# A change to a kernel

A Trainium2 kernel in Tile. Each change is traced through the code before it is run; then its result is given, and at the end why.

## The inputs

From the reference program:

~~~python
D_MODEL = 1024
BATCH = 1
SEQ = 256
DEPTH = 1
DEC_BATCH = 1
DEC_SEQ = 32
PAST_LEN = 256
CHUNK = 64
A_HEADS = 4
A_HEAD_DIM = 256
A_WIDTH = A_HEADS * A_HEAD_DIM
B_HEADS = 8
B_HEAD_DIM = 128
B_WIDTH = B_HEADS * B_HEAD_DIM
IDX_HEADS = 8
IDX_DIM = 64
TOPK_MAX = 256
Q_BLOCK = 16
N_BUCKETS = 32
MAX_DISTANCE = 128
LN_EPS = 1e-5
HEAD_NORM_EPS = 1e-6
DN_ALPHA = (2 * DEPTH) ** 0.25
DN_BETA = (8 * DEPTH) ** -0.25
COL_SIZES = (A_WIDTH, A_WIDTH, A_WIDTH, A_WIDTH, A_WIDTH, A_HEADS, A_HEADS,
             B_WIDTH, B_WIDTH, B_WIDTH, B_WIDTH, IDX_HEADS * IDX_DIM, IDX_DIM, IDX_HEADS,
             D_MODEL, D_MODEL)
IN_COLS = sum(COL_SIZES)
kernel_name = 'hybrid_mlstm_dsa_stream_step'
_drawn_inputs = setup_inputs
def setup_inputs(seed: int = 0) -> dict:
    key = jax.random.key(seed)
    ks = jax.random.split(key, 20)
    nrm = lambda i, shape: jax.random.normal(ks[i], shape, jnp.float32)
    return {
        'x_prompt': nrm(0, (BATCH, SEQ, D_MODEL)),
        'x_sample': nrm(1, (DEC_BATCH, DEC_SEQ, D_MODEL)),
        'cache_k': nrm(2, (DEC_BATCH, PAST_LEN, B_HEADS, B_HEAD_DIM)),
        'cache_v': nrm(3, (DEC_BATCH, PAST_LEN, B_HEADS, B_HEAD_DIM)),
        'cache_idx_k': nrm(4, (DEC_BATCH, PAST_LEN, IDX_DIM)),
        'state_C': nrm(5, (DEC_BATCH, A_HEADS, A_HEAD_DIM, A_HEAD_DIM)) * 0.1,
        'state_n': nrm(6, (DEC_BATCH, A_HEADS, A_HEAD_DIM)) * 0.5,
        'state_m': nrm(7, (DEC_BATCH, A_HEADS)),
        'w_in': nrm(8, (D_MODEL, IN_COLS)) * (D_MODEL ** -0.5),
        'b_gates': jnp.concatenate([0.1 * nrm(9, (A_HEADS,)),
                                    jnp.linspace(3.0, 6.0, A_HEADS, dtype=jnp.float32) + 0.01 * nrm(10, (A_HEADS,))]),
        'a_norm_g': 1.0 + 0.01 * nrm(11, (A_WIDTH,)),
        'w_out_a': nrm(12, (A_WIDTH, D_MODEL)) * (A_WIDTH ** -0.5) * DN_BETA,
        'w_out_b': nrm(13, (B_WIDTH, D_MODEL)) * (B_WIDTH ** -0.5) * DN_BETA,
        'w_o': nrm(14, (D_MODEL, D_MODEL)) * (D_MODEL ** -0.5) * DN_BETA,
        'rel_bias': 0.2 * nrm(15, (N_BUCKETS, B_HEADS)),
        'ln_g': 1.0 + 0.01 * nrm(16, (D_MODEL,)),
        'ln_b': 0.01 * nrm(17, (D_MODEL,)),
    }
def setup_inputs(seed=0):
    import zlib
    import numpy as np
    out = dict(_drawn_inputs(seed))
    spreads = {}
    factors = {'cache_k': 4.35,
     'cache_v': 3.473,
     'cache_idx_k': 3.929,
     'a_norm_g': 8.0,
     'w_out_b': 2.891,
     'rel_bias': 8.0,
     'ln_g': 5.714,
     'ln_b': 5.743}
    for name, (base, spread) in spreads.items():
        noise = np.random.default_rng([zlib.crc32(name.encode()), seed]).standard_normal(out[name].shape)
        drawn = base * np.exp(spread * noise) if base else spread * noise
        out[name] = __import__('jax').numpy.asarray(drawn.astype(out[name].dtype))
    for name, factor in factors.items():
        out[name] = (out[name] * factor).astype(out[name].dtype)
    return out
~~~

## The kernel

This version passes the check below. Parts that the changes do not touch are left out, as marked.

~~~python
from collections import defaultdict
from contextlib import ExitStack
import numpy as np
import concourse.bass as bass
import concourse.tile as tile
from concourse import mybir
from concourse._compat import with_exitstack
F32 = mybir.dt.float32
F32R = mybir.dt.float32r
BF = mybir.dt.bfloat16
AF = mybir.ActivationFunctionType
OP = mybir.AluOpType
AX = mybir.AxisListType
PSUM = bass.MemoryType.PSUM
DRAM = bass.MemoryType.DRAM
D = 1024
TP = 256
TS = 32
T = TP + TS
KT = D // 128
AH, AD = 4, 256
BH, BD = 8, 128
IH, ID = 8, 64
CHUNK = 64
WARM = 15
MID = 4
FIRST = 5
LATE = 5
CROW = 272
LEAD = T + 128 * FIRST
CALM = 8
PAST = 256
ALPHA = 2.0 ** 0.25
LN_EPS = 1e-5
HEAD_EPS = 1e-6
NREL = 416
REL0 = 287
RUNS = (8, 12, 16, 23, 32, 46, 64, 91)
MASK = -1e30
NOT_ADMISSIBLE = -3.0e38
TAKEN = -3.39e38
TAKEN_LIMIT = -3.2e38
SIZES = [("qa", 1024), ("ka", 1024), ("va", 1024), ("oa", 1024), ("za", 1024), ("ia", 4), ("fa", 4),
         ("qb", 1024), ("kb", 1024), ("vb", 1024), ("zb", 1024), ("qi", 512), ("ki", 64), ("wi", 8),
         ("ga", 1024), ("gb", 1024)]
START = {}
_o = 0
for _n, _s in SIZES:
    START[_n] = _o
    _o += _s
def tile_order():
    order = [("sm", 0)] + [("qi", j) for j in range(4)]
    for h in range(BH):
        order += [("qb", h), ("kb", h)]
        if h == 3:
            order += [("vb", j) for j in range(8)]
    for h in range(AH):
        for n in ("qa", "ka"):
            order += [(n, 2 * h), (n, 2 * h + 1)]
    order += [("va", j) for j in range(8)]
    order += [("zb", j) for j in range(8)]
    for h in range(AH):
        for j in (2 * h, 2 * h + 1):
            order += [("oa", j), ("za", j)]
    for j in range(8):
        order += [("gb", j), ("wb", j)]
    for j in range(8):
        order += [("ga", j), ("wa", j)]
    order += [("wo", k) for k in range(KT)]
    return order
ORDER = tile_order()
NT = len(ORDER)
POS = {t: i for i, t in enumerate(ORDER)}
def ap_of(t, offset, dims):
    return bass.AP(tensor=t.tensor, offset=t.offset + offset, ap=dims)
@with_exitstack
def body(ctx, tc, a, o):
    nc = tc.nc
    pe, act, dve, pool, sp = nc.tensor, nc.scalar, nc.vector, nc.gpsimd, nc.sync
    P = ctx.enter_context(tc.tile_pool(name="keep", bufs=1))
    ps = ctx.enter_context(tc.tile_pool(name="ps", bufs=1, space=PSUM))
    dr = ctx.enter_context(tc.tile_pool(name="dr", bufs=1, space=DRAM))
    ctx.enter_context(tc.manual_schedule())
    def sb(name, shape, dt=F32, tag=None, bufs=1):
        return P.tile(shape, dt, name=name, tag=tag or name, bufs=bufs)
    def bank(name, n=512):
        return ps.tile([128, 512], F32, name=name, tag="side", bufs=6)
    jobs = defaultdict(list)
    procs = []
    def at(slot, fn, *args):
        jobs[slot].append((fn, args))
    def start(slot, gen):
        at(slot, procs.append, gen)
    quads = tuple(slice(32 * i, 32 * i + 32) for i in range(4))
    def carry(out, turned, rows):
        for i in rows:
            for k in range(4):
                pool.tensor_copy(out(quads[k], quads[i]), turned(quads[i], quads[k]))
    store, lazy, masked = {}, {}, []
    stage = {}
    split = {}
    high = set()
    loaded = set()
    def load_tile(t):
        if t >= NT or t in loaded:
            return
        loaded.add(t)
        stage[t] = sb(f"wst{t}", [128, KT * 128], tag="wst", bufs=8)
        sp.dma_start(stage[t], a["w"][:, t - FIRST])
    def pair(name):
        if name == NT - 1:
            own = sb("wown", [128, 2, KT * 128], F32R, tag="a1")
            return own[:, 0], own[:, 1]
        return (sb(f"wh{name}", [128, KT * 128], F32R, tag="wh", bufs=4),
                sb(f"wl{name}", [128, KT * 128], F32R, tag="wl", bufs=4))
    def split_hi(t):
        if t >= NT or t in high:
            return
        load_tile(t)
        split[t] = pair(t)
        act.copy(split[t][0], stage[t])
        high.add(t)
    def split_lo(t):
        if t >= NT:
            return
        wh, wl = split[t]
        dve.tensor_tensor(wl, stage[t], wh.bitcast(F32), OP.subtract)
    xh = sb("xh", [128, KT, T], F32R)
    xl = sb("xl", [128, KT, T], F32R)
    wp = bank("warm_p")
    ones = nc.const_aps.tensor(1.0, (128, 256), BF)
    def keep_warm(n):
        for _ in range(n):
            pe.matmul(wp[:, :256], lhsT=ones[:, :128], rhs=ones, start=True, stop=True)
    keep_warm(WARM)
    early = sb("early", [128, 2064], tag="v1l")
    bms = early[:, 512:1088].rearrange("p (g t) -> p g t", g=2)
    kiT = early[:, 1088:1376]
    cki = early[:, 1376:1632]
    early2 = sb("early2", [8, NREL + 40], tag="vaT")
    rtab, rbt = early2[:, 0:NREL], early2[:, NREL:]
    lead = [sb(f"wst_k{k}", [128, KT * 128], tag="wst", bufs=8) for k in range(KT)]
    cut = T + 128
    mid = cut + 256
    sp.dma_start(lead[0][:, 0:cut], a["first"][:, 0, 0:cut])
    act.dma_start(lead[0][:, cut:mid], a["first"][:, 0, cut:mid])
    act.dma_start(lead[0][:, mid:LEAD], a["first"][:, 0, mid:])
    sp.dma_start(lead[1][:, 0:T], a["first"][:, 1, 0:T])
    sp.dma_start(lead[1][:, T:LEAD], a["first"][:, 1, T:])
    for k in range(2, KT):
        sp.dma_start(lead[k][:, 0:LEAD], a["first"][:, k])
    whf = sb("whf", [128, 256], F32R, tag="a1")
    leads = []
    for k in range(KT):
        raw = lead[k]
        act.copy(xh[:, k], raw[:, 0:T])
        dve.tensor_tensor(xl[:, k], raw[:, 0:T], xh[:, k].bitcast(F32), OP.subtract)
        if k == 0:
            leads.append(([raw[:, T:LEAD]], None))
            continue
        wh, wl = pair(f"_k{k}")
        c = 256 if k == 1 else 0
        if c:
            dve.tensor_copy(whf, raw[:, T:T + c])
        act.copy(wh[:, c:LEAD - T], raw[:, T + c:LEAD])
        for part, cols in ((whf, slice(0, c)), (wh, slice(c, LEAD - T))):
            if cols.stop:
                own = slice(T + cols.start, T + cols.stop)
                dve.tensor_tensor(wl[:, cols], raw[:, own], part[:, cols].bitcast(F32), OP.subtract)
        leads.append(([whf, wh] if c else [wh], wl))
    for t in range(FIRST, FIRST + 3):
        load_tile(t)
    cst = sb("cst", [128, TS + 12])
    sp.dma_start(cst, a["cst"])
    smask, small, bz, ang = cst[:, 0:TS], cst[0:4, TS:TS + 3], cst[:, TS + 3:TS + 4], cst[:, TS + 4:TS + 12]
    load_tile(FIRST + 3)
    sp.dma_start(rbt, a["rel_bias"])
    load_tile(FIRST + 4)
    sp.dma_start(cki, ap_of(a["cache_idx_k"], 0, [[0, 2], [PAST, 64], [1, PAST]]))
    def bias_table():
        r = rtab
        row = dr.tile([8, 384], F32, name="rrow")
        rows = dr.tile([8, 320], F32, name="rrows")
        scr = dr.tile([128, 8, 384], F32, name="rscr")
        scs = dr.tile([TS, 8, 320], F32, name="rscs")
        pool.tensor_copy(r[:, REL0 - 7:REL0 + 1], rbt[:, 32:40])
        pool.tensor_copy(r[:, REL0 + 1:REL0 + 8], rbt[:, 17:24])
        for i, n in enumerate(RUNS):
            end = RUNS[i + 1] if i < 7 else 288
            pool.tensor_copy(r[:, REL0 - end + 1:REL0 - n + 1], rbt[:, 8 + i:9 + i].to_broadcast([8, end - n]))
            end = min(end, 129)
            pool.tensor_copy(r[:, REL0 + n:REL0 + end], rbt[:, 24 + i:25 + i].to_broadcast([8, end - n]))
            if i == 3:
                yield
        yield
        sp.dma_start(row, r[:, REL0 - 255:REL0 + 129])
        sp.dma_start(rows, r[:, 0:320])
        yield
        yield
        for c in range(0, 128, 64):
            sp.dma_start(scr[c:c + 64], ap_of(row, 0, [[0, 64], [1, 8 * 384]]))
            yield
        sp.dma_start(scs, ap_of(rows, 0, [[0, TS], [1, 8 * 320]]))
        yield
        yield
        yield
        bm = sb("bm", [128, 8, 384], tag="a5")
        store["bm"] = bm
        sp.dma_start(bm[:, :, 0:256], ap_of(scr, 127, [[8 * 384 - 1, 128], [384, 8], [1, 256]]))
        yield
        for i in range(4):
            sp.dma_start(bms[32 * i:32 * i + 32],
                         ap_of(scs, i * 320 + 31, [[8 * 320 - 1, TS], [4 * 320, 2], [1, T]]))
        yield
        yield
        pool.tensor_copy(bm[:, :, 256:384], bm[:, :, 128:256])
    start(8, bias_table())
    wn = sb("wn", [128, 8])
    wp0 = sb("wp0", [128, 4])
    ws = sb("ws", [128, 2])
    gnat = sb("gnat", [128, 2, 3, 4])
    gns = sb("gns", [128, 3])
    wms = sb("wms", [128, TS])
    decb = sb("decb", [128, 4])
    qscale = sb("qscale", [128, 4, TS])
    wsb = sb("wsb", [128, 4, TS])
    wmat = sb("wmat", [128, 4, 384])
    def evac_small(p):
        sm = early[:, 1632:1920]
        store["sm"] = sm
        act.copy(sm, p[:, :T])
        at(cur[0] + 1, small_parts)
    def small_parts():
        sm = store["sm"]
        act.copy(kiT[0:64], sm[0:64])
        dve.tensor_copy(kiT[64:128], sm[0:64])
        act.copy(kih, kiT[:, :TP])
        dve.tensor_tensor(kil, kiT[:, :TP], kih.bitcast(F32), OP.subtract)
        at(cur[0] + 3, sample_keys)
        gt = sb("gt", [4, 7, T], tag="stC")
        ig = gt[:, 0]
        store["gt"] = gt
        store["ig"] = ig
        act.activation(ig, sm[64:68], AF.Identity, bias=small[:, 0:1])
        start(cur[0] + 1, gates())
        procs.append(index_weights())
        at(cur[0] + 3, lambda: sp.dma_start(o["idx_k"], kiT[0:64]))
    def sample_keys():
        for c, keys in ((slice(0, PAST), cki), (slice(PAST, T), kiT[:, TP:T])):
            act.copy(ksh[:, c], keys)
            dve.tensor_tensor(ksl[:, c], keys, ksh[:, c].bitcast(F32), OP.subtract)
    def index_weights():
        store["rows"] = dr.tile([36, T], F32, name="rwi")
        sp.dma_start(store["rows"], store["sm"][64:100])
        rows = store["rows"][4:12]
        yield
        sp.dma_start(wn, ap_of(rows, 128, [[1, 128], [T, 8], [1, 1]]))
        for e in range(2):
            sp.dma_start(wp0[64 * e:64 * e + 64], ap_of(rows, e * T + 64, [[1, 64], [2 * T, 4], [1, 1]]))
        yield
        for i in range(4):
            sp.dma_start(ws[32 * i:32 * i + 32], ap_of(rows, 2 * i * T + TP, [[1, TS], [T, 2], [1, 1]]))
        c8 = float(np.float32(IH ** -0.5))
        for w in (wn, wp0):
            dve.tensor_scalar(w, w, c8, ID ** -0.5, op0=OP.mult, op1=OP.mult)
        yield
        dve.tensor_scalar(ws, ws, c8, ID ** -0.5, op0=OP.mult, op1=OP.mult)
    def gates():
        ig = store["ig"]
        t = [store["gt"][:, 2 + i] for i in range(4)]
        ones = store["gt"][:, 6]
        pool.memset(store["gt"][:, 5:7], 1.0)
        g9 = sb("g9", [128, 5, 9])
        z, e, f, q, r = (g9[:, i] for i in range(5))
        yield
        sp.dma_start(z, ap_of(store["rows"], 32 * T, [[9, 128], [1, 9]]))
        yield
        yield
        dve.tensor_scalar(z, z, bz, None, op0=OP.add)
        dve.scalar_tensor_tensor(f, z, -1.0, z, op0=OP.mult, op1=OP.max)
        yield
        act.activation(e, f, AF.Exp, scale=-1.0)
        yield
        dve.tensor_scalar(f, e, 2.0, None, op0=OP.add)
        dve.reciprocal(f, f)
        dve.tensor_mul(f, f, e)
        dve.tensor_mul(q, f, f)
        dve.tensor_scalar(r, q, 1.0 / 17.0, None, op0=OP.mult)
        yield
        for k in range(7, 0, -1):
            dve.scalar_tensor_tensor(r, r, 1.0 / (2 * k + 1), q, op0=OP.add, op1=OP.mult)
        yield
        dve.scalar_tensor_tensor(r, r, 1.0, f, op0=OP.add, op1=OP.mult)
        dve.tensor_scalar(z, z, 0.0, None, op0=OP.min)
        dve.scalar_tensor_tensor(z, r, -2.0, z, op0=OP.mult, op1=OP.add)
        lrow = dr.tile([128, 9], F32, name="rlf")
        sp.dma_start(lrow, z)
        yield
        yield
        lf = t[1]
        sp.dma_start(lf, ap_of(lrow, 0, [[T, 4], [1, T]]))
        yield
        yield
        b, m = t[0], t[2]
        dve.tensor_tensor_scan(b[:, :TP], ones[:, :TP], lf[:, :TP], 0.0, op0=OP.mult, op1=OP.add)
        dve.tensor_tensor_scan(b[:, TP:], ones[:, TP:], lf[:, TP:], 0.0, op0=OP.mult, op1=OP.add)
        yield
        dve.tensor_tensor_scan(m[:, :TP], lf[:, :TP], ig[:, :TP], 0.0, op0=OP.add, op1=OP.max)
        dve.tensor_tensor_scan(m[:, TP:], lf[:, TP:], ig[:, TP:], small[:, 2:3], op0=OP.add, op1=OP.max)
        yield
        gt = store["gt"]
        g, emn, wst, u, tail = (gt[:, i] for i in (0, 1, 2, 3, 5))
        ums, dec = tail[:, 0:TS], tail[:, TS:TS + 1]
        dve.tensor_sub(g, ig, b)
        dve.tensor_sub(u, b, m)
        dve.tensor_scalar(ums, u[:, TP:], small[:, 2:3], None, op0=OP.add)
        m_out = sb("m_out", [4, 2])
        dve.tensor_copy(m_out[:, 0:1], m[:, TP - 1:TP])
        dve.tensor_copy(m_out[:, 1:2], m[:, T - 1:T])
        at(cur[0] + 3, lambda: sp.dma_start(o["m"], m_out))
        yield
        act.activation(emn, m, AF.Exp, scale=-1.0)
# ... lines 323 to 327 left out
        rows = dr.tile([6, 4, T], F32, name="rgate")
# ... lines 329 to 332 left out
        for bl in range(2):
            sp.dma_start(gnat[:, bl].rearrange("p q h -> p (q h)"), ap_of(rows, 128 * bl, [[1, 128], [T, 12], [1, 1]]))
        yield
        for q in range(3):
            sp.dma_start(gns[:, q:q + 1], ap_of(rows, 4 * q * T + TP, [[T, 4], [1, TS], [1, 1]]))
        sp.dma_start(wms, ap_of(rows, 12 * T + TP, [[T, 4], [0, TS], [1, TS]]))
        yield
        sp.dma_start(qscale, ap_of(rows, 20 * T, [[0, 128], [T, 4], [1, TS]]))
        sp.dma_start(wsb, ap_of(rows, 8 * T + TP, [[0, 128], [T, 4], [1, TS]]))
        sp.dma_start(decb, ap_of(rows, 20 * T + TS, [[0, 128], [T, 4], [1, 1]]))
        sp.dma_start(wmat[:, :, 0:256], ap_of(rows, 12 * T, [[0, 128], [T, 4], [1, TP]]))
        yield
        yield
# ... lines 346 to 362 left out
    def evac_qi(j, p):
        half = (slice(0, 64), slice(64, 128))
        parts = [(e, slice(t0, t1), slice(c, c + t1 - t0))
                 for e, t0, t1, c in ((0, 64, 128, 128), (0, 128, 256, 0), (1, 64, 256, 192))]
        for e, new, c in parts:
            act.copy(qst[half[e], j, c], p[half[e], new])
        for e in range(2):
            act.copy(qis[half[e], e, j], p[half[e], TP:T])
        for e, new, c in parts:
            own, other = half[e], half[1 - e]
            dve.tensor_tensor(qst[other, j, c], p[own, new], qst[own, j, c].bitcast(F32), OP.subtract)
        for e in range(2):
            own, other = half[e], half[1 - e]
            dve.tensor_tensor(qis[other, e, j], p[own, TP:T], qis[own, e, j].bitcast(F32), OP.subtract)
    def index():
# ... lines 378 to 380 left out
        for j in range(IH // 2):
            p = [bank(f"ix{j}{e}") for e in range(2)]
            both = p[1][:, 256:384]
            pe.matmul(both, lhsT=qst[:, j, 128:256].bitcast(F32), rhs=kiT[:, 0:128], start=True, stop=True)
            for e in range(2):
                for k in (kih, kil):
                    pe.matmul(p[e][:, 0:256], lhsT=qst[:, j, 256 * e:256 * e + 128], rhs=k, start=(k is kih), stop=(k is kil))
            for e in range(2):
                h = 2 * j + e
# ... lines 390 to 392 left out
                for c, w in ((slice(0, 256), wn[:, h:h + 1]), (slice(256, 384), wp0[:, j:j + 1]))[:1 + e]:
                    if j == 0 and (e == 0 or c.start):
                        dve.tensor_scalar(acc[:, c], r[:, c], w, None, op0=OP.mult)
                    else:
                        dve.scalar_tensor_tensor(acc[:, c], r[:, c], w, acc[:, c], op0=OP.mult, op1=OP.add)
            yield
            if j == 1:
                q = [bank(f"ixs{par}") for par in range(2)]
                for par in range(2):
                    for k in (ksh, ksl):
                        pe.matmul(q[par][:, :T], lhsT=qis[:, par].rearrange("p i t -> p (i t)"), rhs=k,
                                  start=(k is ksh), stop=(k is ksl))
                for par in range(2):
                    dve.tensor_scalar(srel[par], q[par][:, :T], 0.0, ws[:, par:par + 1], op0=OP.max, op1=OP.mult)
                dve.tensor_tensor(srel[0], srel[0], srel[1], OP.add)
            if j == 2:
                act.copy(accs[0:64], srel[0][64:128])
                pool.tensor_tensor(accs[0:64], accs[0:64], srel[0][0:64], OP.add)
            if j == 3:
                act.copy(srel[1][0:32], accs[32:64])
                pool.tensor_tensor(accs[0:32], accs[0:32], srel[1][0:32], OP.add)
            yield
        for i in range(1, 4):
            act.copy(accs[32 * i:32 * i + 32], accs[0:32])
        odd = sb("odd", [128, 384], tag="lg", bufs=3)
        dve.tensor_copy(odd[64:128, 0:128], acc[0:64, 256:384])
# ... lines 419 to 421 left out
        for r in range(9):
# ... lines 423 to 430 left out
            yield
        bm = store["bm"]
        dve.memset(acc[0:64, 256:256 + 64], TAKEN)
        dve.memset(acc[0:64, 256 + 64:384], NOT_ADMISSIBLE)
# ... lines 435 to 441 left out
        for h in range(0, 8, 2):
            dve.tensor_tensor(bm[:, h:h + 2], bm[:, h:h + 2], mk[:, None, :].to_broadcast([128, 2, 384]), OP.add)
            masked.extend((h, h + 1))
            yield
    qbT = sb("qbT", [128, 8, T], tag="a1")
    kbT = sb("kbT", [128, 8, T], tag="a2")
    vn = sb("vn", [128, 2, D], tag="a6")
# ... lines 449 to 451 left out
    def load_cache_k():
        lazy["ckT"] = sb("ckT", [128, 8, PAST], tag="a4")
        sp.dma_start(lazy["ckT"], a["cache_k"])
# ... lines 455 to 457 left out
    def two_parts(name, src, hi_tag, lo_tag, bufs=1):
        hi, lo = (sb(f"{name}{n}", list(src.shape), F32R, tag=t, bufs=bufs) for n, t in (("h", hi_tag), ("l", lo_tag)))
        act.copy(hi, src)
        dve.tensor_tensor(lo, src, hi.bitcast(F32), OP.subtract)
        return hi, lo
    def three(out, lh, ll, rh, rl, first=True, last=True):
        pe.matmul(out, lhsT=lh, rhs=rh, start=first, stop=False)
        pe.matmul(out, lhsT=lh, rhs=rl, start=False, stop=False)
        pe.matmul(out, lhsT=ll, rhs=rh, start=False, stop=last)
    def sample_logits():
        two = range(2)
        lazy["as"] = q = [bank(f"as{g}") for g in two]
        for c, keys in ((slice(0, 256), lazy["ckT"]), (slice(256, T), kbT[:, :, TP:T])):
            for g in two:
                for i in range(4):
                    h = 4 * g + i
                    pe.matmul(q[g][32 * i:32 * i + 32, c], lhsT=qbT[:, h, TP:T], rhs=keys[:, h], start=True, stop=True)
    def attn_sample():
        while "sample" not in masked:
# ... lines 477 to 506 left out
        for g in two:
            for b in range(3):
                for i in range(4):
                    c = slice(128 * (4 * g + i), 128 * (4 * g + i) + 128)
                    pe.matmul(q[g][32 * i:32 * i + 32, 0:128],
                              lhsT=pts[:, g, 128 * b + 32 * i:128 * b + 32 * i + 32],
                              rhs=cv[:, b, c] if b < 2 else vs[:, g], start=(b == 0), stop=(b == 2))
        on, turned = (sb(f"on{i}", [128, 2, 128], tag="ba", bufs=2) for i in range(2))
        for g in two:
            act.copy(on[:, g], q[g][:, 0:128])
        yield
        for g in two:
            dve.transpose(turned[:, g], on[:, g])
        rows = dr.tile([2, 128, 128], F32, name="rout")
# ... lines 521 to 523 left out
        for i in range(4):
            sp.dma_start(obT[quads[i], :, TP:T], ap_of(rows, 32 * i, [[128, 32], [32 * 128, 8], [1, 32]]))
    def attn(h):
        while h not in masked:
            yield
        bm = store["bm"]
        qh, ql = two_parts(f"q{h}", qbT[:, h, 128:256], "qph", "qpl")
        kh, kl = two_parts(f"k{h}", kbT[:, h, 0:256], "kph", "kpl")
        yield
        q = bank(f"al{h}")
        pe.matmul(q[:, 256:384], lhsT=qbT[:, h, 0:128], rhs=kbT[:, h, 0:128], start=True, stop=True)
        three(q[:, 0:256], qh, ql, kh, kl)
        lg = sb(f"lg{h}", [128, 384], tag="lg", bufs=3)
# ... lines 537 to 559 left out
        ph, pl = (sb(f"pt{n}{h}", [128, 256], F32R, tag="hn", bufs=2) for n in "hl")
        act.copy(ph, ptf[:, 0:256])
        dve.tensor_tensor(pl, ptf[:, 0:256], ph.bitcast(F32), OP.subtract)
        yield
        c = slice(128 * h, 128 * h + 128)
        q = bank(f"av{h}")
        three(q[:, 0:256], vh, vl, ph, pl, last=False)
        pe.matmul(q[:, 128:256], lhsT=vn[:, 1, c], rhs=pt, start=False, stop=True)
        act.copy(obT[:, h, 0:TP], q[:, 0:TP])
    qaT = sb("qaT", [128, 8, T], tag="a3")
    kaT = sb("kaT", [128, 8, T])
    def load_states():
        lazy["stC"] = sb("stC", [128, 4, 2, 257])
        sp.dma_start(lazy["stC"], a["state_C"])
    def load_state():
        lazy["v1h"] = sb("v1h", [128, AH, 2, 258], F32R, tag="cv")
        lazy["v1l"] = sb("v1l", [128, AH, 2, 258], F32R, tag="v1l")
        pool.memset(lazy["v1h"][:, :, :, 256:258].bitcast(F32), 1.0)
        pool.memset(lazy["v1l"][:, :, :, 256:258].bitcast(F32), 0.0)
    at(POS["zb", 7], load_state)
    at(POS["ka", 5], load_states)
    def mlstm(h):
# ... lines 582 to 586 left out
        GT = lazy["GT"]
# ... lines 588 to 590 left out
        for kd in range(2):
            pe.matmul(s[:, 256:384], lhsT=kaT[:, 2 * h + kd, 128:256], rhs=qaT[:, 2 * h + kd, 128:256],
                      start=(kd == 0), stop=(kd == 1))
        sw = sb(f"sw{h}", [128, 384], tag="sw", bufs=2)
# ... lines 595 to 597 left out
        swl = sb(f"swl{h}", [128, 384], F32R, tag="lg", bufs=3)
        act.copy(swh, sw)
        dve.tensor_tensor(swl, sw, swh.bitcast(F32), OP.subtract)
        v1h, v1l = lazy["v1h"][:, h], lazy["v1l"][:, h]
        v = lazy["va"][:, :, 256 * h:256 * h + 256]
        act.copy(v1h[:, :, 0:256], v)
        dve.tensor_tensor(v1l[:, :, 0:256], v, v1h[:, :, 0:256].bitcast(F32), OP.subtract)
        yield
        yield
        num = [bank(f"n{h}{b}") for b in range(2)]
        for lb, c, sb_ in ((0, 0, 0), (1, 128, 0), (1, 256, 1)):
            first, last = sb_ == 0, sb_ == lb
            c = slice(c, c + 128)
            pe.matmul(num[lb][:, :258], lhsT=swh[:, c], rhs=v1h[:, sb_], start=first, stop=False)
            pe.matmul(num[lb][:, :258], lhsT=swh[:, c], rhs=v1l[:, sb_], start=False, stop=False)
            pe.matmul(num[lb][:, :258], lhsT=swl[:, c], rhs=v1h[:, sb_], start=False, stop=last)
        hn = yield from head_norm(h, num, gnat[:, :, 1, h], tag="hn", bufs=2)
        yield
        turned = qaT[:, d, 0:TP] if h < 2 else sb(f"ht{h}", [128, 2, 256], tag="kw", bufs=2)
        for b in range(2):
            dve.transpose(turned[:, b], hn[:, b])
# ... lines 619 to 621 left out
        for _ in range(4):
            yield
        while "state_done" not in store or cur[0] <= POS["za", 2 * h + 1] + 1:
            yield
        bah, bal = branch_a()
# ... lines 627 to 631 left out
        for vb in range(2):
            j = 2 * h + vb
            act.copy(bah[:, j, :TP], ba[vb])
            dve.tensor_tensor(bal[:, j, :TP], ba[vb], bah[:, j, :TP].bitcast(F32), OP.subtract)
    def k_natural():
        for h in range(AH):
            k = kaT[:, 2 * h:2 * h + 2, 0:TP]
            turned = sb(f"kn{h}", [128, 2, TP], tag="kw", bufs=2)
            for i in range(2):
                dve.transpose(turned[:, i], k[:, i])
            turned = turned.rearrange("p d (b k) -> p b d k", b=2)
            kn = k.rearrange("p b (d k) -> p b d k", d=2)
            for i in range(4):
                carry(lambda p, c: kn[p, :, :, c], lambda p, c: turned[p, :, :, c], (i,))
                yield
    homes = (("hn", "kw"), ("hn", "kw"), ("lg", "lg", "lg", "sw"), ("sw", "ba", "ba", "qs"))
    rings = {"hn": 2, "kw": 2, "lg": 3, "sw": 2, "ba": 2, "qs": 1}
    def k_weighted(h):
        tags = homes[h]
        tiles = [sb(f"kx{h}{i}", [128, 512 // (len(tags) // 2)], F32R, tag=t, bufs=rings[t]) for i, t in enumerate(tags)]
        if len(tags) == 2:
            tiles = [t[:, 256 * b:256 * b + 256] for t in tiles for b in range(2)]
        kwh, kwl = lazy["kw", h] = tiles[:2], tiles[2:]
        for b in range(2):
            k = kaT[:, 2 * h + b, 0:TP]
            act.activation(kwh[b], k, AF.Identity, scale=gnat[:, b, 2, h:h + 1])
            dve.scalar_tensor_tensor(kwl[b], k, gnat[:, b, 2, h:h + 1], kwh[b].bitcast(F32),
                                     op0=OP.mult, op1=OP.subtract)
    def state_prompt(h):
# ... lines 661 to 663 left out
        for kd in range(2):
            g = 2 * h + kd
            p = (bank(f"c{h}{kd}") if g in (2, 3, 4, 7) else
                 ps.tile([128, 512], F32, name=f"c{h}{kd}", tag="proj", bufs=2))
            k = slice(128 * kd, 128 * kd + 128)
            for b in range(2):
                pe.matmul(p[:, :258], lhsT=kwh[b][:, k], rhs=v1h[:, b], start=(b == 0), stop=False)
                pe.matmul(p[:, :258], lhsT=kwh[b][:, k], rhs=v1l[:, b], start=False, stop=False)
                pe.matmul(p[:, :258], lhsT=kwl[b][:, k], rhs=v1h[:, b], start=False, stop=(b == 1))
            act.copy(oc[:, kd, 0:257], p[:, :257])
            if h == AH - 1:
                act.dma_start(o["C_prompt"][:, h, kd:kd + 1], oc[:, kd:kd + 1])
        if h < AH - 1:
            (act if h == 2 else sp).dma_start(o["C_prompt"][:, h], oc)
    def branch_a():
        if "bah" not in lazy:
            lazy["bah"] = sb("bah", [128, 8, T], F32R, tag="a1")
            lazy["bal"] = sb("bal", [128, 8, T], F32R, tag="a6")
        return lazy["bah"], lazy["bal"]
# ... lines 683 to 703 left out
    def load_values():
        va = sb("va", [128, 9 * 256], tag="vaT")
        lazy["va"], lazy["vas"] = va[:, 0:2 * D].rearrange("p (b c) -> p b c", b=2), va[:, 2 * D:]
        def blocks(tile, count, column):
            return ap_of(lazy["vrows"], tile * 128 * T + column, [[T, 32], [32 * T, count], [1, 32]])
        for h in range(AH):
            sp.dma_start(lazy["vas"][quads[h]].rearrange("p (n c) -> p n c", c=32), blocks(2 * h, 8, TP))
        for i in range(8):
            sp.dma_start(lazy["va"][quads[i % 4], i // 4].rearrange("p (n c) -> p n c", c=32), blocks(0, 32, 32 * i))
    def mlstm_sample():
# ... lines 714 to 728 left out
        dve.memset(v1[:, 256:258], 1.0)
        act.copy(v1[:, 0:256], lazy["vas"])
        yield
        yield
# ... lines 733 to 738 left out
        for h in range(AH):
            for kd in range(2):
                pe.matmul(s[quads[h]], lhsT=k3[:, 2 * h + kd], rhs=q3[:, 2 * h + kd], start=(kd == 0), stop=(kd == 1))
        for kd in range(2):
            for h in range(AH):
                pe.matmul(num[quads[h], :257], lhsT=qs[:, 2 * h + kd], rhs=stC[:, h, kd], start=(kd == 0), stop=False)
        p = [bank(f"cs{h}") for h in range(AH)]
        for kd in range(2):
            c = slice(256 * kd, 256 * kd + 256)
            for h in range(AH):
                pe.matmul(p[h][:, c], lhsT=kw[quads[h], 128 * kd:128 * kd + 128], rhs=v1[quads[h], 0:256],
                          start=True, stop=True)
        for h in range(AH):
            dve.tensor_tensor(sw[quads[h], quads[h]], s[quads[h]], wms[quads[h]], OP.mult)
        def added(h):
            dve.scalar_tensor_tensor(stC[:, h, :, 0:256], stC[:, h, :, 0:256], decb[:, h:h + 1],
                                     p[h].rearrange("p (d c) -> p d c", d=2), op0=OP.mult, op1=OP.add)
        yield
        pe.matmul(num[:, :257], lhsT=sw, rhs=v1[:, :257], start=False, stop=True)
        added(0)
        added(1)
# ... lines 760 to 772 left out
        yield
        store["state_done"] = True
        at(cur[0] + 2, lambda: sp.dma_start(o["C_sample"], stC))
        while cur[0] <= POS["za", 7] + 6:
# ... lines 777 to 784 left out
        GT = lazy["GT"]
# ... lines 786 to 791 left out
        for vb in range(2):
            act.copy(bah[:, vb:8:2, TP:T], ba[:, vb])
            dve.tensor_tensor(bal[:, vb:8:2, TP:T], ba[:, vb], bah[:, vb:8:2, TP:T].bitcast(F32), OP.subtract)
    mhalf = sb("mhalf", [128, 3])
    at(20, lambda: dve.memset(mhalf, -0.5))
    tiny = sb("tiny", [128, 1])
    def load_sigmoid():
        act.activation(tiny, mhalf[:, 0:1], AF.Sigmoid)
        yield
    tmp_sig = {}
    def halves(hi, lo, j, v):
        act.copy(lazy[hi][:, j], v)
        dve.tensor_tensor(lazy[lo][:, j], v, lazy[hi][:, j].bitcast(F32), OP.subtract)
    def evac(t, p):
# ... lines 806 to 808 left out
        q = p[:, :T]
        if n == "sm":
            evac_small(p)
        elif n == "qi":
            evac_qi(j, p)
        elif n == "qb":
            act.copy(qbT[:, j], q)
        elif n == "kb":
            act.copy(kbT[:, j], q)
            if j == BH - 1:
                at(t + 3, lambda: sp.dma_start(o["k"], kbT))
        elif n == "vb":
            act.copy(kaT[:, j], q)
            dve.transpose(qaT[:, j], kaT[:, j])
            if j % 2:
# ... lines 824 to 827 left out
            if j == KT - 1:
# ... lines 829 to 831 left out
                for g in range(2):
                    at(t + 9, lambda g=g: sp.dma_start(
                        ap_of(o["v"], TP * D + 512 * g, [[128, 4], [D, TS], [1, 128]]), vs[:, g]))
        elif n == "qa":
            act.copy(qaT[:, j], q)
        elif n == "ka":
            act.mul(kaT[:, j], q, AD ** -0.5)
        elif n == "va":
            raw, turned = (sb(f"va{i}{j}", [128, T], tag="sg", bufs=3) for i in "rt")
            act.copy(raw, q)
            dve.transpose(turned, raw)
            if j == 0:
                lazy["vrows"] = dr.tile([KT, 128, T], F32, name="vrows")
# ... lines 845 to 883 left out
    def moving(n):
        if n == "wb":
            return lazy["bbh"], lazy["bbl"]
        if n == "wa":
            return lazy["bah"], lazy["bal"]
        return xh, xl
    def product(t, side):
# ... lines 891 to 893 left out
            side()
            natural(t, 1)
            return None
        h, l = moving(n)
        wh, wl = split.pop(t)
        p = out_bank(t)
        for k in range(KT):
            if k == MID:
                side()
            c = slice(128 * k, 128 * k + 128)
            pe.matmul(p[:, :T], lhsT=wh[:, c], rhs=h[:, k], start=(k == 0), stop=False)
            pe.matmul(p[:, :T], lhsT=wh[:, c], rhs=l[:, k], start=False, stop=False)
            pe.matmul(p[:, :T], lhsT=wl[:, c], rhs=h[:, k], start=False, stop=(k == KT - 1))
        return p
    def natural(t, rows, columns=(0, 1)):
        k = t - POS["wo", 0]
        if k == 0:
            lazy["yp", rows] = [bank(f"yn{rows}{c}") for c in range(2 if rows < 2 else 1)]
        wh, wl = split[t] if rows < 2 else (None, None)
        h, l = lazy["mxh"], lazy["mxl"]
        first, last = k == 0, k == KT - 1
        three_ = ((h, wh), (h, wl), (l, wh))
        if rows < 2:
            r = slice(128 * rows, 128 * rows + 128)
            for c in columns:
                p = lazy["yp", rows][c]
                c = slice(512 * c, 512 * c + 512)
                for i, (x, w) in enumerate(three_):
                    pe.matmul(p, lhsT=x[:, k, r], rhs=w[:, c], start=first and i == 0, stop=last and i == 2)
            return
        p, = lazy["yp", rows]
        for q in range(4):
            pe.matmul(p[32 * q:32 * q + 32, 0:256], lhsT=lazy["mxs"][:, k], rhs=stage[t][:, 256 * q:256 * q + 256],
                      start=first, stop=last)
    def out_bank(t):
        if t < FIRST:
            return bank(f"pj{t}")
        return ps.tile([128, 512], F32, name=f"pj{t}", tag="proj", bufs=2)
    def first_products():
        p = [out_bank(t) for t in range(FIRST)]
        for k, (wh, wl) in enumerate(leads):
            raw = lead[0][:, 0:T]
            for w, x in ((wh, raw),) if k == 0 else ((wh, xh[:, k]), (wh, xl[:, k]), ([wl], xh[:, k])):
                for t in range(FIRST):
                    new = slice(CHUNK if ORDER[t][0] == "qi" else 0, T)
                    part = w[0] if t < 2 else w[-1]
                    pe.matmul(p[t][:, new], lhsT=part[:, 128 * t:128 * t + 128], rhs=x[:, new],
                              start=(k == 0), stop=(k == KT - 1 and w[0] is wl))
        return p
    def load_tail():
        lazy["xn"] = sb("xn", [128, 2, D], tag="vaT")
        sq = sb("sq", [128, 4, 256], tag="stC")
        lazy["zs"], lazy["gs"], lazy["bs"], lazy["xs"] = (sq[:, i] for i in range(4))
        lazy["bst"] = sb("bst", [128, 2, 2, 6], tag="sg", bufs=3)
        lazy["bss"] = sb("bss", [128, 4, 6])
        sp.dma_start(lazy["xn"], a["x_nat"][0:TP].rearrange("(b p) c -> p b c", p=128))
        sp.dma_start(lazy["xs"], ap_of(a["x_nat"], TP * D, [[256, 4], [D, TS], [1, 256]]))
    def load_affine():
        lazy["z"] = sb("z_", [128, 2, D], tag="xl")
        gb = sb("lngb", [128, 2, D], tag="xh")
        lazy["g"], lazy["b"] = gb[:, 0], gb[:, 1]
        sp.dma_start(gb, ap_of(a["ln_gb"], 0, [[0, 128], [D, 2], [1, D]]))
        for i, n in enumerate("gb"):
            sp.dma_start(lazy[n + "s"], ap_of(a["ln_gb"], D * i, [[256, 4], [0, TS], [1, 256]]))
    at(POS["ga", 3], load_tail)
    at(POS["wo", 0], load_affine)
    def statistics(b, r, records):
        mv = sb(f"mv{b}", [128, 2])
        nr = sb(f"nr{b}", [128, 2])
        dve.bn_aggr(mv[r], records)
        dve.tensor_scalar(mv[r, 1:2], mv[r, 1:2], LN_EPS, None, op0=OP.add)
        pool.tensor_tensor(nr[r, 1:2], mv[r, 1:2], mhalf[r, 0:1], OP.pow)
        return mv, nr
    def finish():
        z, zs, bst, bss = lazy["z"], lazy["zs"], lazy["bst"], lazy["bss"]
        g, be = lazy["g"], lazy["b"]
        def residual(b, c):
            half = slice(512 * c, 512 * c + 512)
            dve.scalar_tensor_tensor(z[:, b, half], lazy["xn"][:, b, half], ALPHA, lazy["yp", b][c],
                                     op0=OP.mult, op1=OP.add)
            dve.bn_stats(bst[:, b, c], z[:, b, half])
        def centred(b):
            mv, nr = statistics(b, slice(0, 128), bst[:, b].rearrange("p a b -> p (a b)"))
            dve.scalar_tensor_tensor(z[:, b], z[:, b], mv[:, 0:1], g, op0=OP.subtract, op1=OP.mult)
            return nr[:, 1:2]
        def scaled(b, rs):
            for c in (slice(0, 512), slice(512, 1024)):
                dve.scalar_tensor_tensor(z[:, b, c], z[:, b, c], rs, be[:, c], op0=OP.mult, op1=OP.add)
        def put(b, c):
            c = slice(512 * c, 512 * c + 512)
            sp.dma_start(o["y"][128 * b:128 * b + 128, c], z[:, b, c])
        late = range(NT - LATE, NT)
        lazy["oc"] = sb("oc_all", [128, AH, 2, CROW], tag="a6")
# ... lines 987 to 992 left out
        for rows in range(2):
# ... lines 994 to 1009 left out
        dve.scalar_tensor_tensor(zs, zs, nr[:, 1:2], lazy["bs"], op0=OP.mult, op1=OP.add)
        sp.dma_start(ap_of(o["y"], TP * D, [[256, 4], [D, TS], [1, 256]]), zs)
        residual(0, 1)
        rs = centred(0)
# ... lines 1014 to 1032 left out
        start(POS["za", 2 * h + 1] - 2, mlstm(h))
    start(POS["zb", 0], mlstm_sample())
    start(POS["zb", 0], load_sigmoid())
    start(POS["gb", 3], k_natural())
    for h in range(AH):
        at(POS["ga", 4] + h, k_weighted, h)
    cur = [0]
    def side():
        for fn, args in jobs.pop(cur[0], []):
            fn(*args)
        for g in list(procs):
            if next(g, StopIteration) is StopIteration:
                procs.remove(g)
    first = first_products()
    for t in (FIRST, FIRST + 1):
        split_hi(t)
        split_lo(t)
    split_hi(FIRST + 2)
    held = {FIRST: (0, 1), FIRST + 1: (2,), FIRST + 2: (3,), FIRST + 3: (4,)}
    for t in range(FIRST, NT - LATE):
        cur[0] = t
        for i in range(FIRST, t + 10):
            load_tile(i)
        if FIRST < t < CALM:
            evac(t - 1, prev)
        for i in held.get(t, ()):
            evac(i, first[i])
        if t < CALM:
            split_hi(t + 3)
        split_lo(t + 2)
        if t >= CALM:
            evac(t - 1, prev)
            split_hi(t + 3)
        prev = product(t, side)
    finish()
    assert not procs and not jobs, (procs, jobs)
def constants():
    i = np.arange(TS)
    s, l = np.meshgrid(i, i, indexing="ij")
    return np.tile(np.where(s > l, MASK, 0.0), (4, 1)).astype(np.float32)
def pack_weights(x, w_in, w_out_a, w_out_b, w_o):
    first = np.zeros((128, KT, LEAD), np.float32)
    first[:, :, :T] = x.T.reshape(KT, 128, T).transpose(1, 0, 2)
    w = np.zeros((128, NT, KT, 128), np.float32)
    for t, (n, j) in enumerate(ORDER):
        if n == "sm":
            cols = ((0, "ki", 64), (64, "ia", 4), (68, "wi", 8), (96, "fa", 4))
            for at, src, size in cols:
                w[:, t, :, at:at + size] = (w_in[:, START[src]:START[src] + size]
                                            .reshape(KT, 128, size).transpose(1, 0, 2))
            continue
        if n == "wo":
            w[:, t] = w_o[128 * j:128 * j + 128].reshape(128, KT, 128)
            continue
        if n in START:
            src, c = w_in, START[n] + 128 * j
        else:
            src, c = {"wa": w_out_a, "wb": w_out_b}[n], 128 * j
        w[:, t] = src[:, c:c + 128].reshape(KT, 128, 128).transpose(1, 0, 2)
    first[:, :, T:] = w[:, :FIRST].transpose(0, 2, 1, 3).reshape(128, KT, 128 * FIRST)
    return first, np.ascontiguousarray(w[:, FIRST:]).reshape(128, NT - FIRST, KT * 128)
def kernel(x_prompt, x_sample, cache_k, cache_v, cache_idx_k, state_C, state_n, state_m,
           w_in, b_gates, a_norm_g, w_out_a, w_out_b, w_o, rel_bias, ln_g, ln_b):
    import concourse.bacc as bacc
    from concourse.bass_utils import run_bass_kernel_spmd
    f = lambda v: np.asarray(v)
    c = np.ascontiguousarray
    x = np.concatenate([f(x_prompt)[0], f(x_sample)[0]], axis=0)
    bg = f(b_gates)
    small = np.zeros((128, 3), np.float32)
    small[:4] = np.stack([bg[:4], bg[4:], f(state_m)[0]], axis=1)
    cst = np.concatenate([constants(), small, np.repeat(bg[4:], 32)[:, None], f(a_norm_g).reshape(8, 128).T], axis=1)
    rb = f(rel_bias).T
    st = np.concatenate([f(state_C)[0], f(state_n)[0][:, :, None]], axis=2)
    first, w = pack_weights(x, f(w_in), f(w_out_a), f(w_out_b), f(w_o))
    ins = {
        "first": first,
        "w": w,
        "x_nat": x,
        "cst": c(cst),
        "rel_bias": c(np.concatenate([rb, rb[:, 7::-1]], axis=1)),
        "cache_idx_k": c(f(cache_idx_k)[0].T),
        "cache_k": c(f(cache_k)[0].transpose(2, 1, 0)),
        "cache_v": c(f(cache_v)[0].reshape(2, 128, D).transpose(1, 0, 2)),
        "state_C": c(st.reshape(4, 2, 128, 257).transpose(2, 0, 1, 3)),
        "ln_gb": np.stack([f(ln_g), f(ln_b)]),
    }
    outs = {"y": (T, D), "k": (128, 8, T), "v": (T, D), "idx_k": (64, T),
            "C_prompt": (128, 4, 2, CROW), "C_sample": (128, 4, 2, 257), "m": (4, 2)}
    nc = bacc.Bacc("TRN2", target_bir_lowering=False, num_devices=1, dynamic_dma_scratch_size=1024)
    arrays, a, o = {}, {}, {}
    for name, v in ins.items():
        arrays["in_" + name] = v
        a[name] = nc.dram_tensor("in_" + name, v.shape, mybir.dt.from_np(v.dtype), kind="ExternalInput").ap()
    for name, shape in outs.items():
        o[name] = nc.dram_tensor("out_" + name, shape, F32, kind="ExternalOutput").ap()
    with tile.TileContext(nc) as tc:
        body(tc, a, o)
    r = run_bass_kernel_spmd(nc, [arrays], core_ids=[0]).results[0]
# ... lines 1132 to 1134 left out
    v = r["v"].reshape(T, BH, BD)
    ki = r["idx_k"].T
    cp = r["C_prompt"][..., :257].transpose(1, 2, 0, 3).reshape(4, 256, 257)
    cs = r["C_sample"].transpose(1, 2, 0, 3).reshape(4, 256, 257)
    m = r["m"]
    return tuple(c(t[None]) for t in (
        y[:TP], y[TP:], k[:TP], v[:TP], ki[:TP], cp[:, :, :256], cp[:, :, 256], m[:, 0],
        k[TP:], v[TP:], ki[TP:], cs[:, :, :256], cs[:, :, 256], m[:, 1]))
~~~

## The check

Each version is built for the chip and then run in the instruction-level simulator with its race detector on. The run must end, and the outputs must be finite and agree with the reference within bounds. A version can fail by a data race, a semaphore race, a deadlock, NaN or inf, wrong values, a read of memory that it has not written, or a refusal by the build. The simulator fills memory that was never written with NaN and refuses most reads of bytes that still belong to an earlier tile. Tile gives a tile its slot at its first write; tiles of one tag take their slots in the order in which the code first writes them, while other ready work may be reordered; a deadlock over slots is found when the kernel is built.

## Change 1, to the kernel above

~~~diff
--- before.py
+++ after.py
@@ -29,6 +29,7 @@
 CROW = 272
 LEAD = T + 128 * FIRST
 CALM = 8
+SMALL = 80
 PAST = 256
 ALPHA = 2.0 ** 0.25
 LN_EPS = 1e-5
@@ -149,7 +150,7 @@
     sp.dma_start(lead[1][:, T:LEAD], a["first"][:, 1, T:])
     for k in range(2, KT):
         sp.dma_start(lead[k][:, 0:LEAD], a["first"][:, k])
-    whf = sb("whf", [128, 256], F32R, tag="a1")
+    whfs = sb("whf", [128, 2, 256], F32R, tag="a1")
     leads = []
     for k in range(KT):
         raw = lead[k]
@@ -159,8 +160,9 @@
             leads.append(([raw[:, T:LEAD]], None))
             continue
         wh, wl = pair(f"_k{k}")
-        c = 256 if k == 1 else 0
+        c = 256 if k < 3 else 0
         if c:
+            whf = whfs[:, k - 1]
             dve.tensor_copy(whf, raw[:, T:T + c])
         act.copy(wh[:, c:LEAD - T], raw[:, T + c:LEAD])
         for part, cols in ((whf, slice(0, c)), (wh, slice(c, LEAD - T))):
@@ -226,9 +228,9 @@
     wsb = sb("wsb", [128, 4, TS])
     wmat = sb("wmat", [128, 4, 384])
     def evac_small(p):
-        sm = early[:, 1632:1920]
+        sm = early[:SMALL, 1632:1920]
         store["sm"] = sm
-        act.copy(sm, p[:, :T])
+        act.copy(sm, p[:SMALL, :T])
         at(cur[0] + 1, small_parts)
     def small_parts():
         sm = store["sm"]
@@ -250,8 +252,8 @@
             act.copy(ksh[:, c], keys)
             dve.tensor_tensor(ksl[:, c], keys, ksh[:, c].bitcast(F32), OP.subtract)
     def index_weights():
-        store["rows"] = dr.tile([36, T], F32, name="rwi")
-        sp.dma_start(store["rows"], store["sm"][64:100])
+        store["rows"] = dr.tile([SMALL - 64, T], F32, name="rwi")
+        sp.dma_start(store["rows"], store["sm"][64:SMALL])
         rows = store["rows"][4:12]
         yield
         sp.dma_start(wn, ap_of(rows, 128, [[1, 128], [T, 8], [1, 1]]))
@@ -273,7 +275,7 @@
         g9 = sb("g9", [128, 5, 9])
         z, e, f, q, r = (g9[:, i] for i in range(5))
         yield
-        sp.dma_start(z, ap_of(store["rows"], 32 * T, [[9, 128], [1, 9]]))
+        sp.dma_start(z, ap_of(store["rows"], 12 * T, [[9, 128], [1, 9]]))
         yield
         yield
         dve.tensor_scalar(z, z, bz, None, op0=OP.add)
@@ -937,7 +939,8 @@
                 for t in range(FIRST):
                     new = slice(CHUNK if ORDER[t][0] == "qi" else 0, T)
                     part = w[0] if t < 2 else w[-1]
-                    pe.matmul(p[t][:, new], lhsT=part[:, 128 * t:128 * t + 128], rhs=x[:, new],
+                    rows = SMALL if t == 0 else 128
+                    pe.matmul(p[t][:rows, new], lhsT=part[:, 128 * t:128 * t + rows], rhs=x[:, new],
                               start=(k == 0), stop=(k == KT - 1 and w[0] is wl))
         return p
     def load_tail():
@@ -1076,7 +1079,7 @@
     w = np.zeros((128, NT, KT, 128), np.float32)
     for t, (n, j) in enumerate(ORDER):
         if n == "sm":
-            cols = ((0, "ki", 64), (64, "ia", 4), (68, "wi", 8), (96, "fa", 4))
+            cols = ((0, "ki", 64), (64, "ia", 4), (68, "wi", 8), (76, "fa", 4))
             for at, src, size in cols:
                 w[:, t, :, at:at + size] = (w_in[:, START[src]:START[src] + size]
                                             .reshape(KT, 128, size).transpose(1, 0, 2))
~~~

### Trace

1. The hunks in order.
- Hunk 1 adds `SMALL = 80`.
- Hunk 2 turns `whf` [128, 256] into `whfs` [128, 2, 256] F32R, tag "a1", bufs=1.
- Hunk 3 sets `c = 256` for k = 1 and 2 and binds `whf = whfs[:, k - 1]`; it touches the tags "wh" and "wl" and the list `leads`.
- Hunk 4 limits `sm` and its copy out of PSUM to partitions 0..79.
- Hunk 5 shrinks the DRAM tile `rwi` from 36 to 16 rows, loaded from `sm[64:80]`.
- Hunk 6 moves the read of `z` from offset 32·T to 12·T.
- Hunk 7 makes the matmuls of tile 0 write `p[0][:80]` with an 80-column `lhsT`.
- Hunk 8 moves the "fa" weights from column 96 to column 76.

2. Size and users of tag "a1". `whfs` takes 2·256·4 = 2048 bytes per partition. `qbT` in the same tag takes 8·288·4 = 9216, so the slot does not grow. The next tile of the tag, `qbT`, is first written by `act.copy(qbT[:, j], q)` at the evacuation of tile 5. The readers of `whfs` are two `dve` subtractions and the matmuls of `first_products`, all issued before `product(5)`. Does holding the slot until the k = 2 matmuls close a cycle? Those matmuls need `lead[2]`, `xh`, `xl`, a "wh" and a "wl" slot, and none of these waits on `qbT`. No cycle through "a1".

3. The lead loop by hand.
- k = 0: `continue` before `whf` is named.
- k = 1: c = 256, `whf = whfs[:, 0]`, DVE copies `raw[:, 288:544]`; ACT writes `wh[:, 256:640]` from `raw[:, 544:928]` (LEAD = 928). `wl[:, 0:256]` uses `whf`, `wl[:, 256:640]` uses `wh`. `leads[1] = ([whfs[:, 0], wh], wl)`.
- k = 2: the same with `whfs[:, 1]`. `part[:, cols]` with `cols = slice(0, 256)` covers the whole 256-column view just written by `dve.tensor_copy`.
- k = 3..7: c = 0; the tuple names `whf`, still bound from k = 2, but `if cols.stop:` skips it. `leads` gets `[wh]`.

Rebinding `whf` does not alter the view already stored in `leads[1]`. The new `dve.tensor_copy` sits between the `xl[:, 2]` subtraction and the `wl` subtraction that reads it; Tile tracks that read-after-write on the tile.

4. Does any matmul read the unwritten `wh[:, 0:256]` at k = 2? `part = w[0] if t < 2 else w[-1]`. For t = 0 the columns are 0:80 of `whfs[:, 1]`, for t = 1 128:256 of it, and for t = 2, 3, 4 they are 256:384, 384:512 and 512:640 of `wh`. All were written. With `[wl]` both indices give `wl`, written over 0:640. The stop test `k == KT - 1 and w[0] is wl` is true only in the third pass at k = 7.

5. Slots of "wh" and "wl" (4 each): k = 1..4 take the four slots, k = 5 waits for the release of k = 1's tiles, which follows the k = 1 matmuls. At k = 2 `wh` is still written by ACT and read by PE, so it still gets a slot and a release. The count of tiles per tag is unaltered.

6. The 80-row matmul. The output starts at PSUM partition 0, `lhsT` is [128, 80], `rhs` is [128, 288] since `ORDER[0][0]` is "sm" and `new = slice(0, T)`. At k = 0 the operands are plain F32 with `start=True`; at k ≥ 1 they are F32R. The Trainium skill, "PSUM — Partial Sum Buffer", states that a first matmul clears the written-bits on ⌈M/32⌉·32 partitions, here 0..95, and reports silicon doing so for M = 70 and for float32r matmuls. All 22 matmuls of the group (1 + 7·3) name partitions 0..79 and columns 0..287, so the first overwrites and the others add. The page's warning concerns the inactive partitions 80..95, whose bits are set over stale data; that matters only to a later matmul without a start flag. Each printed group on a reused "side" bank opens with a start flag over its own partitions. `bank("pj0")` is a tile of its own, so the five open groups do not share a bank. On whether an F32R stationary operand of 80 columns is restricted further, the Trainium skill does not say; 80 is even and a multiple of 16, and the 80 columns start at element 0.

7. Who reads partitions 80..127 of `p[0]`? `evac` takes `q = p[:, :T]` as a view only and calls `evac_small(p)`, which copies `p[:SMALL, :T]`. The copy starts at partition 0 on both sides and spans 80. Three lines at the head of `evac` are left out.

8. Readers of `sm`: `sm[0:64]` twice, `sm[64:68]` for `ig`, and `sm[64:SMALL]` for the DMA, all inside the 80 rows written. `early[80:128, 1632:1920]` now stays unwritten; the other views `bms` (512:1088), `kiT` (1088:1376) and `cki` (1376:1632) end before column 1632. Other uses of `early` or `store["sm"]`, if any, lie in lines left out.

9. Host layout against row numbers. Columns: ki 0..63, ia 64..67, wi 68..75, fa 76..79. They do not overlap and end at 80. In `rwi`, row r is partition 64 + r: ia rows 0..3, wi rows 4..11, fa rows 12..15. `rows = store["rows"][4:12]` still selects wi. Its furthest read, `ws` at i = 3, starts at 6T + 256 and reaches 7T + 287 within the slice, the last element of row 11.

10. The moved read of `z`. The offset is 12·288 = 3456 and the pattern [[9, 128], [1, 9]] covers 1152 = 4·288 elements, ending at 4607. The tile holds 16·288 = 4608, so it ends on the last element. Partition p gets head p // 32, matching `bz = np.repeat(bg[4:], 32)`. Writer before reader: `small_parts` appends `index_weights()` during the jobs of a slot, and its first step, the DMA into `rwi`, is traced in that same `side()` call. `gates()` starts one slot later and reads after a `yield`, through the same tile. The store spans 16 partitions from 64, SBUF to DRAM on SP, with no cast.

11. Weighing. Every new view is written before it is read, and the offsets agree between host and kernel. The riskiest new data access is the read at `12 * T`, closed by `(76, "fa", 4)` together with `store["sm"][64:SMALL]`. The remaining risk is a possible refusal of the 80-column F32R matmul, for which no printed line or rule gives a ground. The version is expected to pass.

Verdict before the run: it passes the check (chance of passing: 80 in 100).

### Result

The version passed the check.

## Why change 1 passed

A near version read memory that it had not written, or went out of bounds:

~~~text
RuntimeError: Attempt to read data for psum tensor pj0_192 (id: 2) accessed memory that's partially uninitialized
~~~

From that version to this one:

~~~diff
--- before.py
+++ after.py
@@ -30,5 +30,5 @@
 LEAD = T + 128 * FIRST
 CALM = 8
-SMALL = 100
+SMALL = 80
 PAST = 256
 ALPHA = 2.0 ** 0.25
@@ -229,7 +229,7 @@
     wmat = sb("wmat", [128, 4, 384])
     def evac_small(p):
-        sm = early[:, 1632:1920]
+        sm = early[:SMALL, 1632:1920]
         store["sm"] = sm
-        act.copy(sm, p[:, :T])
+        act.copy(sm, p[:SMALL, :T])
         at(cur[0] + 1, small_parts)
     def small_parts():
@@ -253,6 +253,6 @@
             dve.tensor_tensor(ksl[:, c], keys, ksh[:, c].bitcast(F32), OP.subtract)
     def index_weights():
-        store["rows"] = dr.tile([36, T], F32, name="rwi")
-        sp.dma_start(store["rows"], store["sm"][64:100])
+        store["rows"] = dr.tile([SMALL - 64, T], F32, name="rwi")
+        sp.dma_start(store["rows"], store["sm"][64:SMALL])
         rows = store["rows"][4:12]
         yield
@@ -276,5 +276,5 @@
         z, e, f, q, r = (g9[:, i] for i in range(5))
         yield
-        sp.dma_start(z, ap_of(store["rows"], 32 * T, [[9, 128], [1, 9]]))
+        sp.dma_start(z, ap_of(store["rows"], 12 * T, [[9, 128], [1, 9]]))
         yield
         yield
@@ -1080,5 +1080,5 @@
     for t, (n, j) in enumerate(ORDER):
         if n == "sm":
-            cols = ((0, "ki", 64), (64, "ia", 4), (68, "wi", 8), (96, "fa", 4))
+            cols = ((0, "ki", 64), (64, "ia", 4), (68, "wi", 8), (76, "fa", 4))
             for at, src, size in cols:
                 w[:, t, :, at:at + size] = (w_in[:, START[src]:START[src] + size]
~~~

The weakest place is the narrowed projection of tile 0. With `rows = SMALL if t == 0 else 128`, the matmuls of `first_products` write only partitions 0..79 of the PSUM tile `pj0`, so every reader of it has to stop at partition 80. The line that ensures this is `act.copy(sm, p[:SMALL, :T])` in `evac_small`, with `sm = early[:SMALL, 1632:1920]`.

The near version had `SMALL = 100` but kept `act.copy(sm, p[:, :T])`. Its matmuls wrote partitions 0..99 while the copy read all 128, leaving 28 unwritten. The message names `pj0_192` as "partially uninitialized"; it does not name the instruction, but this copy is the only read of `pj0` that differs between the two versions, and the version that passed writes fewer partitions of the tile (80 against 100), so any other read past partition 99 would have failed there too. In the original kernel the same full copy was safe because `p[t][:, new]` wrote all 128 partitions.

The rule comes from the message: a read of PSUM bytes the tile has not written is refused. The value 80 is not itself the cure; a copy bounded at 100 was not run. On a chip (not run), the Trainium skill, "PSUM — Partial Sum Buffer", says unwritten bytes keep old data, and no printed reader of `sm` in the near version went past row 100.

The trace in hindsight. Step 7 decided it: it asked who reads partitions 80..127 of `p[0]` and closed on `p[:SMALL, :T]`, the line the near version lacked. Step 11 ranked the read at `12 * T` as the riskiest access; the near run points to the PSUM copy of step 7. Steps 7 and 8 rested partly on left-out lines (the head of `evac`, other uses of `early` and `store["sm"]`), and the pass shows no unwritten read there. The doubt of steps 6 and 11 about the 80-column F32R `lhsT` is settled for the build and the simulator; on a chip it was not run.

To carry over. When a change narrows the partitions that a matmul group writes into a PSUM tile, list every reader of that tile and check that its partition range is narrowed to the same bound.
